# A change to a kernel

A Trainium2 kernel in raw Bass for eight cores. Each change is traced through the code before it is run; then its result is given, and at the end why.

## The inputs

From the reference program:

~~~python
D_MODEL = 2048
BATCH = 8
SEQ = 2048
DEPTH = 2
N_META = 16
MLSTM_W = D_MODEL // 2
CONV_W = D_MODEL - MLSTM_W
MLSTM_HEADS = 4
DV = MLSTM_W // MLSTM_HEADS
DQK = DV // 2
QK_W = MLSTM_HEADS * DQK
CHUNK = 64
CONV_K = 3
D_FF = -(-8 * D_MODEL // (3 * 256)) * 256
GATE_CAP = 15.0
EPS = 1e-6
SPLIT_SIZES = (QK_W, QK_W, MLSTM_W, MLSTM_W, MLSTM_HEADS, MLSTM_HEADS, CONV_W, CONV_W, CONV_W)
D_IN = sum(SPLIT_SIZES)
kernel_name = "hymba_mlstm_shortconv_swiglu"
def setup_inputs(seed: int = 0) -> dict:
    key = jax.random.key(seed)
    ks = jax.random.split(key, 14)
    nrm = lambda k, shape, s: jax.random.normal(k, shape, jnp.float32) * s
    gain = lambda k, shape: 1.0 + 0.02 * jax.random.normal(k, shape, jnp.float32)
    b_i = nrm(ks[4], (DEPTH, MLSTM_HEADS), 0.1)
    b_f = 3.0 + nrm(ks[5], (DEPTH, MLSTM_HEADS), 0.5)
    return {
        "x": nrm(ks[0], (BATCH, SEQ, D_MODEL), 1.0),
        "meta_tokens": nrm(ks[1], (N_META, D_MODEL), 1.0),
        "norm_mix_w": gain(ks[2], (DEPTH, D_MODEL)),
        "w_in": nrm(ks[3], (DEPTH, D_MODEL, D_IN), D_MODEL ** -0.5),
        "b_gates": jnp.concatenate([b_i, b_f], axis=-1),
        "conv_w": nrm(ks[6], (DEPTH, CONV_K, CONV_W), CONV_K ** -0.5),
        "mlstm_norm_w": gain(ks[7], (DEPTH, MLSTM_W)),
        "w_out": nrm(ks[8], (DEPTH, D_MODEL, D_MODEL), D_MODEL ** -0.5),
        "norm_ffn_w": gain(ks[9], (DEPTH, D_MODEL)),
        "w_gate": nrm(ks[10], (DEPTH, D_MODEL, D_FF), D_MODEL ** -0.5),
        "w_up": nrm(ks[11], (DEPTH, D_MODEL, D_FF), D_MODEL ** -0.5),
        "w_down": nrm(ks[12], (DEPTH, D_FF, D_MODEL), D_FF ** -0.5),
        "norm_final_w": gain(ks[13], (D_MODEL,)),
    }
~~~

## The kernel

This version passes the check below.

~~~python
from contextlib import ExitStack
import numpy as np
import concourse.bass as bass
import concourse.mybir as mybir
from concourse.bass_utils import run_bass_kernel_spmd
F32 = mybir.dt.float32
BF16 = mybir.dt.bfloat16
AF = mybir.ActivationFunctionType
ALU = mybir.AluOpType
D = 2048
KC = 16
NH = 4
DQK = 128
DV = 256
DFF = 5632
NX = 1024
NM = 16
T = NX + NM
EPS = 1e-6
GATE_CAP = 15.0
ENGS = ("sync", "scalar", "vector", "gpsimd", "tensor")
C_NMW, C_NFW, C_NFIN, C_MNW, C_CVW, C_BG, NCOLS = 0, 32, 64, 80, 96, 144, 160
FF_BLOCKS = [(0, 15), (15, 15), (30, 14)]
GROUPS = [[(0, 348), (348, 346), (694, 346)], [(0, 512), (512, 512)]]
X_GROUPS = [(NM, 512), (NM + 512, 512)]
SEGS = [0, NM, 348, 512, 528, 694, T]
CHUNKS = [[(0, NM)] + [(NM + 128 * i, 128) for i in range(8)], [(128 * i, 128) for i in range(8)]]
NSLOT = 4
PLANS = [
    [("v", 0), ("qk", 0), ("v", 1), ("qk", 1), ("og", 0), ("conv", 0), ("og", 1), ("qk", 2), ("v", 2), ("og", 2),
     ("conv", 1), ("qk", 3), ("v", 3), ("og", 3), ("conv", 2), ("conv", 3)],
    [("v", 0), ("qk", 0), ("og", 0), ("v", 1), ("qk", 1), ("conv", 0), ("og", 1), ("qk", 2), ("v", 2), ("og", 2),
     ("qk", 3), ("v", 3), ("og", 3), ("conv", 1), ("conv", 2), ("conv", 3)],
]
SLOT_COLS = 256
V0_COLS = SLOT_COLS + 8
class Buf:
    __slots__ = ("name", "w", "rs", "excl")
    def __init__(self, name, excl=False):
        self.name = name
        self.w = None
        self.rs = []
        self.excl = excl
class Op:
    __slots__ = ("eng", "fn", "deps", "dma_key", "signal", "count", "group")
    def __init__(self, eng, fn, dma_key, group):
        self.eng = eng
        self.fn = fn
        self.deps = []
        self.dma_key = dma_key
        self.signal = dma_key is not None
        self.count = None
        self.group = group
class Prog:
    def __init__(self):
        self.ops = {e: [] for e in ENGS}
    def op(self, eng, fn, reads=(), writes=(), dma_key=None, group=None):
        o = Op(eng, fn, dma_key, group)
        deps = {}
        def add(p):
            if p is None:
                return
            if p.eng == "tensor" and eng == "tensor":
                return
            if group is not None and p.group == group:
                return
            deps[id(p)] = p
        for r in reads:
            add(r.w)
            if r.excl:
                for rd in r.rs:
                    if rd.eng != eng:
                        add(rd)
        for w in writes:
            add(w.w)
            for rd in w.rs:
                add(rd)
        for w in writes:
            w.w = o
            w.rs = []
        for r in reads:
            if dma_key is None:
                r.rs = [rd for rd in r.rs if rd.eng != eng or rd.dma_key is not None]
            r.rs.append(o)
        deps.pop(id(o), None)
        o.deps = list(deps.values())
        for p in o.deps:
            p.signal = True
        self.ops[eng].append(o)
        return o
    def dma_keys(self):
        ks = set()
        for e in ENGS:
            for o in self.ops[e]:
                if o.dma_key is not None:
                    ks.add(o.dma_key)
        return sorted(ks)
    def emit(self, sems):
        cnt = {}
        for e in ENGS:
            for o in self.ops[e]:
                if not o.signal:
                    continue
                key = ("dma", o.dma_key) if o.dma_key is not None else ("eng", e)
                cnt[key] = cnt.get(key, 0) + (16 if o.dma_key is not None else 1)
                o.count = (key, cnt[key])
        def run(e):
            def body(engobj):
                seen = {}
                for o in self.ops[e]:
                    need = {}
                    for p in o.deps:
                        k, v = p.count
                        if seen.get(k, 0) >= v:
                            continue
                        if need.get(k, 0) < v:
                            need[k] = v
                    for k, v in need.items():
                        engobj.wait_ge(sems[k], v)
                        seen[k] = v
                    ins = o.fn(engobj)
                    if o.signal:
                        k, v = o.count
                        ins.then_inc(sems[k], 16 if k[0] == "dma" else 1)
            return body
        return {e: run(e) for e in ENGS}
def heads_layout():
    q0, k0, v0, o0, g0, u0, b0, c0 = 0, 512, 1024, 2048, 3072, 3080, 4104, 5128
    def cols_of(base, i, w):
        return np.arange(base + i * w, base + (i + 1) * w)
    def qk(h):
        return np.concatenate([cols_of(q0, h, 128), cols_of(k0, h, 128)])
    def v(h):
        return cols_of(v0, h, 256)
    def og(h):
        return cols_of(o0, h, 256)
    def conv(p):
        a, b = 2 * p, 2 * p + 1
        return [np.concatenate([cols_of(u0, a, 128), cols_of(c0, a, 128)]),
                np.concatenate([cols_of(b0, a, 128), cols_of(u0, b, 128)]),
                np.concatenate([cols_of(c0, b, 128), cols_of(b0, b, 128)])]
    at = {"qk": qk, "v": v, "og": og}
    v0g = np.concatenate([v(0), np.arange(g0, g0 + 8)])
    rest = []
    for kind, i in PLANS[0]:
        if (kind, i) != ("v", 0):
            rest += conv(i) if kind == "conv" else [at[kind](i)]
    return v0g, rest
def build_nc():
    nc = bass.Bass("TRN2", target_bir_lowering=False)
    def din(name, shape):
        return nc.dram_tensor(name, shape, F32, kind="ExternalInput").ap()
    x_d = din("x", [2 * NX, D])
    meta_d = din("meta", [NM, D])
    w_v0_d = din("w_v0", [2, 128, KC * V0_COLS])
    w_in_d = din("w_in", [2, 23, 128, KC * SLOT_COLS])
    w_out_d = din("w_out", [2, 8, 128, KC * SLOT_COLS])
    w_gu_d = din("w_gu", [2, 44, 128, KC * SLOT_COLS])
    w_dn_d = [din(f"w_dn{i}", [2, 8, 128, nb * SLOT_COLS]) for i, (tb, nb) in enumerate(FF_BLOCKS)]
    cols_d = din("cols", [128, NCOLS])
    cst_d = din("cst", [128, 512])
    out_d = nc.dram_tensor("out", [2 * NX, D], F32, kind="ExternalOutput").ap()
    cst_s = [nc.dram_tensor(f"cst_keep{l}", [128, NH * (DV + 1)], F32, kind="Internal").ap() for l in range(2)]
    P = Prog()
    es = ExitStack()
    with es:
        sb = lambda name, shape, dt: es.enter_context(nc.sbuf_tensor(name, shape, dt))
        hT = sb("hT", [128, KC, T], F32)
        hb = sb("hb", [128, KC, T], BF16)
        mx = sb("mx", [128, KC, T], BF16)
        wb = [sb(f"wb{i}", [128, KC * (V0_COLS if i == 0 else SLOT_COLS)], BF16) for i in range(NSLOT)]
        QK_N = 2 * 2 * T
        VT_N = 2 * 9 * (DV + 2)
        qv = sb("qv", [128, QK_N + VT_N], BF16)
        SW = 516
        scr = sb("scr", [128, 3, SW], F32)
        rrow = sb("rrow", [128, T], F32)
        acc = sb("acc", [128, T], F32)
        rcol = sb("rcol", [128, 9], F32)
        ssq = sb("ssq", [128, 9], F32)
        cst = sb("cst_sb", [128, 384], F32)
        cols = sb("cols_sb", [128, NCOLS], F32)
        ident_bf = sb("ident_bf", [128, 128], BF16)
        U_bf = sb("U_bf", [128, 128], BF16)
        eps_col = sb("eps_col", [128, 1], F32)
        one_col = sb("one_col", [128, 1], F32)
        graw = sb("graw", [128, 9, 8], F32)
        gth = sb("gth", [128, 9, 8], F32)
        gli = sb("gli", [128, 9, 4], F32)
        glf = sb("glf", [128, 9, 4], F32)
        gcol = sb("gcol", [128, 9, 4], F32)
        bcol = sb("bcol", [128, 9, 4], F32)
        gres = sb("gres", [128, 9, 4], F32)
        glf3 = sb("glf3", [128, 3, 9, 4], BF16)
        cstate = sb("cstate", [128, NH, DV + 1], F32)
        cbf = sb("cbf", [128, DV + 2], BF16)
        ctail = sb("ctail", [128, 16, 2], F32)
        ebc = sb("ebc", [128, 128], F32)
        tmpm = sb("tmpm", [128, 128], F32)
        atm = sb("atm", [128, 128], F32)
        swt = sb("swt", [128, 128], BF16)
        qtil = sb("qtil", [128, 128], BF16)
        ktil = sb("ktil", [128, 128], BF16)
        hmn = sb("hmn", [128, DV], BF16)
        ep = sb("ep", [128, 8], F32)
        banks = [es.enter_context(nc.psum_tensor(f"bank{i}", [128, 512], F32)) for i in range(8)]
        ident_f = cst[:, 0:128]
        maskneg = cst[:, 128:256]
        ones_f = cst[:, 256:384]
        def grid(name, n, m):
            return [[Buf(f"{name}{i}_{j}") for j in range(m)] for i in range(n)]
        b_hT, b_hb, b_mx = grid("hT", KC, 6), grid("hb", KC, 6), grid("mx", KC, 6)
        b_wb = [Buf(f"wb{i}") for i in range(NSLOT)]
        b_qk, b_vt = [Buf("qk0"), Buf("qk1")], [Buf("vt0"), Buf("vt1")]
        b_scr = [Buf(f"scr{i}") for i in range(3)]
        b_r = [Buf(f"r{g}") for g in range(6)]
        b_acc = [Buf(f"acc{g}") for g in range(6)]
        b_rcol = [Buf(f"rcol{c}") for c in range(9)]
        b_bank = [Buf(f"bank{i}", excl=True) for i in range(8)]
        b_cst, b_cols, b_idb, b_ub, b_eps = Buf("cst"), Buf("cols"), Buf("idb"), Buf("ub"), Buf("eps")
        b_graw, b_gth, b_gli, b_glf, b_gcol, b_bcol, b_gres, b_glf3 = (
            Buf(n) for n in ("graw", "gth", "gli", "glf", "gcol", "bcol", "gres", "glf3"))
        b_cstate = [Buf(f"cst{i}") for i in range(NH)]
        b_keep = [Buf("keep0"), Buf("keep1")]
        b_cbf, b_ctail = Buf("cbf"), [Buf(f"ctail{i}") for i in range(16)]
        b_ebc, b_tmpm, b_atm, b_swt, b_qtil, b_ktil, b_hmn, b_ep = (
            Buf(n) for n in ("ebc", "tmpm", "atm", "swt", "qtil", "ktil", "hmn", "ep"))
        def mm(out, lhsT, rhs, start, stop, reads, writes):
            P.op("tensor", lambda e: e.matmul(out, lhsT=lhsT, rhs=rhs, start=start, stop=stop), reads, writes)
        def tr(out, in_, ident, reads, writes):
            P.op("tensor", lambda e: e.transpose(out, in_, ident), reads, writes)
        def act(out, in_, func, reads, writes, bias=None, scale=None, accum_out=None):
            kw = {}
            if bias is not None:
                kw["bias"] = bias
            if scale is not None:
                kw["scale"] = scale
            if accum_out is not None:
                kw["accum_out"] = accum_out
            P.op("scalar", lambda e: e.activation(out, in_, func, **kw), reads, writes)
        def tt(out, in0, in1, op, reads, writes):
            P.op("vector", lambda e: e.tensor_tensor(out, in0, in1, op), reads, writes)
        def stt(out, in0, scalar, in1, op0, op1, reads, writes):
            P.op("vector", lambda e: e.scalar_tensor_tensor(out, in0, scalar, in1, op0, op1), reads, writes)
        def ts(out, in0, s1, s2, op0, op1, reads, writes):
            if s2 is None:
                P.op("vector", lambda e: e.tensor_scalar(out, in0, s1, None, op0), reads, writes)
            else:
                P.op("vector", lambda e: e.tensor_scalar(out, in0, s1, s2, op0, op1), reads, writes)
        def cp(out, in_, reads, writes, eng="vector"):
            if eng == "scalar":
                act(out, in_, AF.Copy, reads, writes)
            else:
                P.op("vector", lambda e: e.tensor_copy(out, in_), reads, writes)
        def memset(ap, val, writes):
            P.op("vector", lambda e: e.memset(ap, val), (), writes)
        def dma(eng, out, in_, reads, writes, key):
            P.op(eng, lambda e: e.dma_start(out=out, in_=in_), reads, writes, dma_key=key)
        stream = []
        for hf in range(2):
            for l in range(2):
                place, n = {}, 0
                for what in PLANS[0][1:]:
                    place[what] = n
                    n += 3 if what[0] == "conv" else 1
                stream.append((w_v0_d[l], KC * V0_COLS))
                for what in PLANS[l][1:]:
                    for i in range(3 if what[0] == "conv" else 1):
                        stream.append((w_in_d[l, place[what] + i], KC * SLOT_COLS))
                stream += [(w_out_d[l, i], KC * SLOT_COLS) for i in range(8)]
                for bi, (tb, nb) in enumerate(FF_BLOCKS):
                    stream += [(w_gu_d[l, tb + j], KC * SLOT_COLS) for j in range(nb)]
                    stream += [(w_dn_d[bi][l, i], nb * SLOT_COLS) for i in range(8)]
        wst = {"use": 0, "load": 0}
        def wfetch():
            i = wst["load"]
            if i < len(stream):
                s = i % NSLOT
                src, n = stream[i]
                dma("gpsimd", wb[s][:, 0:n], src, (), [b_wb[s]], f"wb{s}")
                wst["load"] = i + 1
        def wuse(width=SLOT_COLS):
            s = wst["use"] % NSLOT
            wst["use"] += 1
            return (lambda k, off, n: wb[s][:, k * width + off:k * width + off + n]), b_wb[s]
        ring = {"i": 0, "set": [0, 1, 2, 3, 4]}
        def next_bank():
            st = ring["set"]
            b = st[ring["i"] % len(st)]
            ring["i"] += 1
            return b
        pend = {"later": [], "steps": None, "credit": 0.0, "rate": 0.0}
        def after(n, fn):
            pend["later"].append([n, fn])
        def run_later(every=False):
            due = []
            for item in pend["later"]:
                item[0] -= 1
                if item[0] <= 0 or every:
                    due.append(item)
            pend["later"] = [i for i in pend["later"] if i not in due]
            for item in due:
                item[1]()
        at = {"og": -1, "qk": -1, "v": -1, "A": -1, "B": -1, "s": 0}
        def step_ready():
            nch, s = len(cur["chunks"]), at["s"]
            if pend["steps"] is None:
                return False
            t0, n = cur["chunks"][(s - 2) % nch]
            ok_c = s < 2 or at["og"] >= len(cur["groups"]) * ((s - 2) // nch) + over(t0, n)[-1]
            ok_b = not 1 <= s <= NH * nch or at["v"] >= (s - 1) // nch
            ok_a = s >= NH * nch or at["qk"] >= s // nch
            return ok_a and ok_b and ok_c
        def run_step():
            if next(pend["steps"], None) is None:
                pend["steps"] = None
            at["s"] += 1
        def steps_until(what, h):
            while at[what] < h:
                assert step_ready()
                run_step()
                pend["credit"] -= 1.0
        def tick(weight=1.0):
            run_later()
            if pend["steps"] is not None:
                pend["credit"] = min(pend["credit"] + pend["rate"] * weight, 3.0)
                while pend["credit"] >= 1.0 and step_ready():
                    pend["credit"] -= 1.0
                    run_step()
        cur = {"hf": 0, "groups": GROUPS[0], "chunks": CHUNKS[0]}
        def segs(t0, n):
            return [i for i in range(len(SEGS) - 1) if t0 < SEGS[i + 1] and SEGS[i] < t0 + n]
        def on(bufs, g):
            return [bufs[i] for i in segs(*cur["groups"][g])]
        def over(t0, n):
            return [g for g, (a, m) in enumerate(cur["groups"]) if t0 < a + m and a < t0 + n]
        def unit(wap, bw, off, src, bsrc, order, g):
            t0, tn = cur["groups"][g]
            b = next_bank()
            for i, k in enumerate(order):
                mm(banks[b][:, 0:tn], wap(k, off, 128), src[:, k, t0:t0 + tn], i == 0, i == len(order) - 1,
                   [bw] + on(bsrc[k], g), [b_bank[b]])
            return b
        ALLK = list(range(KC))
        def norm_row(g):
            t0, tn = cur["groups"][g]
            b = next_bank()
            mm(banks[b][:, 0:tn], ones_f, acc[:, t0:t0 + tn], True, True, [b_cst] + on(b_acc, g), [b_bank[b]])
            act(rrow[:, t0:t0 + tn], banks[b][:, 0:tn], AF.Ln, [b_bank[b], b_eps], on(b_r, g), bias=eps_col[:, 0:1], scale=1.0 / D)
            act(rrow[:, t0:t0 + tn], rrow[:, t0:t0 + tn], AF.Exp, on(b_r, g), on(b_r, g), scale=-0.5)
        def norm_col(g):
            cs = [c for c, (t0, n) in enumerate(cur["chunks"]) if over(t0, n) and over(t0, n)[-1] == g]
            b = next_bank()
            for c in cs:
                t0, n = cur["chunks"][c]
                mm(banks[b][0:n, c:c + 1], acc[:, t0:t0 + n], ones_f[:, 0:1], True, True,
                   [b_cst] + [b_acc[i] for i in segs(t0, n)], [b_bank[b]])
            parts = [[c] for c in cs if cur["chunks"][c][1] < 128] + [[c for c in cs if cur["chunks"][c][1] == 128]]
            for p in parts:
                if not p:
                    continue
                n = cur["chunks"][p[0]][1]
                o, bf = rcol[0:n, p[0]:p[-1] + 1], [b_rcol[c] for c in p]
                act(o, banks[b][0:n, p[0]:p[-1] + 1], AF.Ln, [b_bank[b], b_eps], bf, bias=eps_col[0:n, 0:1], scale=1.0 / D)
                act(o, o, AF.Exp, bf, bf, scale=-0.5)
        def residual(f, g, b, wcol, final):
            t0, tn = cur["groups"][g]
            h = hT[:, f, t0:t0 + tn]
            tt(h, banks[b][:, 0:tn], h, ALU.add, [b_bank[b]], on(b_hT[f], g))
            if wcol is None:
                return
            a = acc[:, t0:t0 + tn]
            if f == 0:
                act(a, h, AF.Square, on(b_hT[f], g), on(b_acc, g))
            else:
                si = (f * len(cur["groups"]) + g) % 3
                sq = scr[:, si, 0:tn]
                act(sq, h, AF.Square, on(b_hT[f], g), [b_scr[si]])
                tt(a, a, sq, ALU.add, [b_scr[si]], on(b_acc, g))
            w = cols[:, wcol + f:wcol + f + 1]
            if final:
                act(h, h, AF.Copy, [b_cols], on(b_hT[f], g), scale=w)
            else:
                act(hb[:, f, t0:t0 + tn], h, AF.Copy, [b_cols] + on(b_hT[f], g), on(b_hb[f], g), scale=w)
        def stage(j):
            return mx[:, 4 * j:4 * j + 4, :].rearrange("p a b -> p (a b)").bitcast(F32), [b for k in range(4 * j, 4 * j + 4) for b in b_mx[k]]
        def qv_stage(j):
            return qv[:, 4096 * j:4096 * (j + 1)].bitcast(F32), b_qk + b_vt
        def fetch_x(hf, c, st, bst, key):
            t0, n = CHUNKS[hf][c]
            if hf == 0 and c == 0:
                src = meta_d[:, :]
            else:
                r0 = hf * NX + 128 * (c - (1 if hf == 0 else 0))
                src = x_d[r0:r0 + 128, :]
            dma("sync", st[0:n, 0:D], src, (), bst, key)
        def load_tile(c, st, bst, wcol):
            t0, n = cur["chunks"][c]
            gs = segs(t0, n)
            junk = scr[:, :, :].rearrange("p a b -> p (a b)").bitcast(BF16)
            act(junk[0:n, 0:D], st[0:n, 0:D], AF.Square, bst, b_scr + [b_rcol[c]], accum_out=ssq[0:n, c:c + 1])
            o = rcol[0:n, c:c + 1]
            act(o, ssq[0:n, c:c + 1], AF.Ln, [b_rcol[c], b_eps], [b_rcol[c]], bias=eps_col[0:n, 0:1], scale=1.0 / D)
            act(o, o, AF.Exp, [b_rcol[c]], [b_rcol[c]], scale=-0.5)
            for kq in range(4):
                b = next_bank()
                for j in range(4):
                    k = 4 * kq + j
                    tr(banks[b][:, n * j:n * j + n], st[0:n, 128 * k:128 * k + 128], ident_f[0:n, 0:n],
                       bst + [b_cst], [b_bank[b]])
                pv = banks[b][:, 0:4 * n].rearrange("p (a b) -> p a b", a=4)
                ks = range(4 * kq, 4 * kq + 4)
                cp(hT[:, 4 * kq:4 * kq + 4, t0:t0 + n], pv, [b_bank[b]], [b_hT[k][g] for k in ks for g in gs],
                   eng="scalar" if kq % 2 else "vector")
                wv = cols[:, wcol + 4 * kq:wcol + 4 * kq + 4].unsqueeze(2).broadcast_to([128, 4, n])
                tt(hb[:, 4 * kq:4 * kq + 4, t0:t0 + n], pv, wv, ALU.mult, [b_bank[b], b_cols],
                   [b_hb[k][g] for k in ks for g in gs])
            if c > 0:
                row_of(c - 1)
        def row_of(c):
            t0, n = cur["chunks"][c]
            gs = segs(t0, n)
            b = next_bank()
            tr(banks[b][:, 0:n], rcol[0:n, c:c + 1].broadcast_to([n, 128]), ident_f[0:n, 0:n], [b_rcol[c], b_cst], [b_bank[b]])
            cp(rrow[:, t0:t0 + n], banks[b][:, 0:n], [b_bank[b]], [b_r[g] for g in gs])
        def store_tile(hf, groups, i, st, bst, key):
            c = i + (1 if hf == 0 else 0)
            t0, n = CHUNKS[hf][c]
            gs = segs(t0, n)
            for kq in range(4):
                b = next_bank()
                for j in range(4):
                    k = 4 * kq + j
                    tr(banks[b][:, 128 * j:128 * j + 128], hT[:, k, t0:t0 + 128], ident_f,
                       [b_hT[k][g] for g in gs] + [b_cst], [b_bank[b]])
                o = st[:, 512 * kq:512 * kq + 512]
                if kq % 2:
                    act(o, banks[b][:, :], AF.Copy, [b_bank[b], b_rcol[c]], bst, scale=rcol[:, c:c + 1])
                else:
                    ts(o, banks[b][:, :], rcol[:, c:c + 1], None, ALU.mult, None, [b_bank[b], b_rcol[c]], bst)
            r0 = hf * NX + 128 * i
            dma("sync", out_d[r0:r0 + 128, :], st[:, 0:D], bst, (), key)
        qk_v = qv[:, 0:QK_N].rearrange("p (h s t) -> p h s t", h=2, s=2)
        vt = qv[:, QK_N:QK_N + VT_N].rearrange("p (h c d) -> p h c d", h=2, c=9)
        def v_unit(h, wap, bw, width, c, l):
            par = h % 2
            steps_until("B", h - 2)
            if c == len(cur["chunks"]) - 1:
                at["v"] = h
            t0, n = cur["chunks"][c]
            gs = segs(t0, n)
            b = next_bank()
            for k in range(KC):
                mm(banks[b][0:n, 0:width], hb[:, k, t0:t0 + n], wap(k, 0, width), k == 0, k == KC - 1,
                   [b_hb[k][g] for g in gs] + [bw], [b_bank[b]])
            act(vt[0:n, par, c, 0:DV], banks[b][0:n, 0:DV], AF.Copy, [b_bank[b], b_rcol[c]], [b_vt[par]],
                scale=rcol[0:n, c:c + 1])
            if width > SLOT_COLS:
                stt(graw[0:n, c, :], banks[b][0:n, DV:DV + 8], rcol[0:n, c:c + 1], cols[0:n, C_BG + 8 * l:C_BG + 8 * l + 8],
                    ALU.mult, ALU.add, [b_bank[b], b_rcol[c], b_cols], [b_graw])
            tick(0.75)
        def qk_units(h, wap, bw, g):
            par = h % 2
            steps_until("A", h - 2)
            if g == len(cur["groups"]) - 1:
                at["qk"] = h
            t0, tn = cur["groups"][g]
            b = unit(wap, bw, 0, hb, b_hb, ALLK, g)
            stt(qk_v[:, par, 0, t0:t0 + tn], banks[b][:, 0:tn], DQK ** -0.5, rrow[:, t0:t0 + tn], ALU.mult, ALU.mult,
                [b_bank[b]] + on(b_r, g), [b_qk[par]])
            tick()
            b = unit(wap, bw, 128, hb, b_hb, ALLK, g)
            tt(qk_v[:, par, 1, t0:t0 + tn], banks[b][:, 0:tn], rrow[:, t0:t0 + tn], ALU.mult, [b_bank[b]] + on(b_r, g), [b_qk[par]])
            tick()
        def og_slot(h):
            wap, bw = wuse()
            for g, (t0, tn) in enumerate(cur["groups"]):
                for j in range(2):
                    b = unit(wap, bw, 128 * j, hb, b_hb, ALLK, g)
                    s = scr[:, 2 - j, 0:tn]
                    tt(s, banks[b][:, 0:tn], rrow[:, t0:t0 + tn], ALU.mult, [b_bank[b]] + on(b_r, g), [b_scr[2 - j]])
                    if j == 1:
                        for jj in range(2):
                            act(mx[:, 2 * h + jj, t0:t0 + tn], scr[:, 2 - jj, 0:tn], AF.Sigmoid, [b_scr[2 - jj]], on(b_mx[2 * h + jj], g))
                        at["og"] = len(cur["groups"]) * h + g
                    tick()
            wfetch()
        def conv_pair(l, hf, p):
            ws = [wuse()]
            for cc in range(2):
                c = 2 * p + cc
                ws.append(wuse())
                at = [(0, 0), (0, 128), (1, 0)] if cc == 0 else [(1, 128), (2, 0), (2, 128)]
                (u_s, u_o), (c_s, c_o), (b_s, b_o) = at
                wc = [cols[:, C_CVW + l * 24 + j * 8 + c:C_CVW + l * 24 + j * 8 + c + 1] for j in range(3)]
                for g, (t0, tn) in enumerate(cur["groups"]):
                    ai = g % 2
                    a, bA = scr[:, ai, :], b_scr[ai]
                    cb, bC = scr[:, 2, 0:tn], b_scr[2]
                    r2, r1 = acc[:, t0:t0 + tn], rrow[:, t0:t0 + tn]
                    b = unit(ws[u_s][0], ws[u_s][1], u_o, hb, b_hb, ALLK, g)
                    if g > 0:
                        pn = cur["groups"][g - 1][1]
                        cp(a[:, 0:2], scr[:, 1 - ai, pn:pn + 2], [b_scr[1 - ai]], [bA])
                    elif hf == 0:
                        memset(a[:, 0:2], 0.0, [bA])
                    else:
                        cp(a[:, 0:2], ctail[:, l * 8 + c, :], [b_ctail[l * 8 + c]], [bA])
                    tt(a[:, 2:2 + tn], banks[b][:, 0:tn], r2, ALU.mult, [b_bank[b]] + on(b_acc, g), [bA])
                    tick()
                    b = unit(ws[c_s][0], ws[c_s][1], c_o, hb, b_hb, ALLK, g)
                    tt(a[:, 2:2 + tn], banks[b][:, 0:tn], a[:, 2:2 + tn], ALU.mult, [b_bank[b]], [bA])
                    tick()
                    b = unit(ws[b_s][0], ws[b_s][1], b_o, hb, b_hb, ALLK, g)
                    ts(cb, a[:, 2:2 + tn], wc[2], None, ALU.mult, None, [bA, b_cols], [bC])
                    stt(cb, a[:, 1:1 + tn], wc[1], cb, ALU.mult, ALU.add, [bA, b_cols], [bC])
                    stt(cb, a[:, 0:tn], wc[0], cb, ALU.mult, ALU.add, [bA, b_cols], [bC])
                    if hf == 0 and g == len(cur["groups"]) - 1:
                        cp(ctail[:, l * 8 + c, :], a[:, tn:tn + 2], [bA], [b_ctail[l * 8 + c]])
                    tt(cb, cb, r1, ALU.mult, on(b_r, g), [bC])
                    tt(mx[:, 8 + c, t0:t0 + tn], banks[b][:, 0:tn], cb, ALU.mult, [b_bank[b], bC], on(b_mx[8 + c], g))
                    tick()
                if cc == 0:
                    wfetch()
            wfetch()
            wfetch()
        def gates_chain():
            act(gth[:, :, :], graw[:, :, :], AF.Tanh, [b_graw], [b_gth], scale=1.0 / GATE_CAP)
            ts(gli[:, :, :], gth[:, :, 0:4], GATE_CAP, None, ALU.mult, None, [b_gth], [b_gli])
            act(glf[:, :, :], gth[:, :, 4:8], AF.Exp, [b_gth], [b_glf], scale=-GATE_CAP)
            act(glf[:, :, :], glf[:, :, :], AF.Ln, [b_glf, b_eps], [b_glf], bias=one_col[:, 0:1])
            ts(glf[:, :, :], glf[:, :, :], -1.0, None, ALU.mult, None, [b_glf], [b_glf])
            ts(glf3[:, 0, :, :], glf[:, :, :], 1.0, None, ALU.mult, None, [b_glf], [b_glf3])
            tt(gres[:, :, :], glf[:, :, :], glf3[:, 0, :, :], ALU.subtract, [b_glf, b_glf3], [b_gres])
            ts(glf3[:, 1, :, :], gres[:, :, :], 1.0, None, ALU.mult, None, [b_gres], [b_glf3])
            tt(gres[:, :, :], gres[:, :, :], glf3[:, 1, :, :], ALU.subtract, [b_glf3], [b_gres])
            ts(glf3[:, 2, :, :], gres[:, :, :], 1.0, None, ALU.mult, None, [b_gres], [b_glf3])
        def gates_sum():
            b = next_bank()
            for c, (t0, n) in enumerate(cur["chunks"]):
                for i3 in range(3):
                    mm(banks[b][0:n, 4 * c:4 * c + 4], U_bf[0:n, 0:n], glf3[0:n, i3, c, :], i3 == 0, i3 == 2,
                       [b_ub, b_glf3], [b_bank[b]])
            nch = len(cur["chunks"])
            c0 = 0
            if cur["chunks"][0][1] < 128:
                n = cur["chunks"][0][1]
                cp(bcol[0:n, 0, :], banks[b][0:n, 0:4], [b_bank[b]], [b_bcol])
                c0 = 1
            cp(bcol[:, c0:nch, :], banks[b][:, 4 * c0:4 * nch].rearrange("p (a b) -> p a b", b=4), [b_bank[b]], [b_bcol])
            tt(gcol[:, 0:nch, :], gli[:, 0:nch, :], bcol[:, 0:nch, :], ALU.subtract, [b_gli, b_bcol], [b_gcol])
        def mlstm_steps(l, hf):
            MBA, MBN, MBC = 5, 6, 7
            bA, bN, bC = b_bank[MBA], b_bank[MBN], b_bank[MBC]
            Bbc_r = banks[MBA][:, 0:128]
            kps_r = banks[MBA][:, 128:192].bitcast(BF16)
            ST_r = banks[MBA][:, 256:384]
            hmT_r = [banks[MBA][:, 384 + 64 * j:448 + 64 * j].bitcast(BF16) for j in range(2)]
            num_r = banks[MBN]
            dC_r = banks[MBC]
            chunks, groups = cur["chunks"], cur["groups"]
            todo = [(h, c) for h in range(NH) for c in range(len(chunks))]
            ns = len(todo)
            if hf > 0:
                cp(cbf[:, 0:DV + 1], cstate[:, 0, :], [b_cstate[0]], [b_cbf], eng="scalar")
            for s in range(ns + 2):
                hasC, hasB, hasA = 0 <= s - 2 < ns, 0 <= s - 1 < ns, s < ns
                if hasB:
                    hB, cB = todo[s - 1]
                    if cB == len(chunks) - 1:
                        at["B"] = hB
                    nB = chunks[cB][1]
                    pB = hB % 2
                    firstB = (hf == 0 and cB == 0)
                    vB = vt[0:nB, pB, cB, 0:DV + 1]
                    if not firstB:
                        mm(num_r[0:nB, 0:DV + 1], qtil[:, 0:nB], cbf[:, 0:DV + 1], True, False, [b_qtil, b_cbf], [bN])
                    mm(num_r[0:nB, 0:DV + 1], swt[0:nB, 0:nB], vB, firstB, True, [b_swt, b_vt[pB]], [bN])
                    mm(dC_r[:, 0:DV + 1], ktil[0:nB, :], vB, True, True, [b_ktil, b_vt[pB]], [bC])
                if hasA:
                    hA, cA = todo[s]
                    if cA == len(chunks) - 1:
                        at["A"] = hA
                    tA, nA = chunks[cA]
                    pA = hA % 2
                    firstA = (hf == 0 and cA == 0)
                    qA, kA = qk_v[:, pA, 0, tA:tA + nA], qk_v[:, pA, 1, tA:tA + nA]
                    tr(Bbc_r[:, 0:nA], bcol[0:nA, cA, hA:hA + 1].broadcast_to([nA, 128]), ident_f[0:nA, 0:nA], [b_bcol, b_cst], [bA])
                    mm(ST_r[0:nA, 0:nA], kA, qA, True, True, [b_qk[pA]], [bA])
                    tr(kps_r[0:nA, :], kA, ident_bf[:, :], [b_qk[pA], b_idb], [bA])
                if hasC:
                    hC, cC = todo[s - 2]
                    tC, nC = chunks[cC]
                    gC = segs(tC, nC)
                    for j in range(2):
                        tr(hmT_r[j][:, 0:nC], hmn[0:nC, 128 * j:128 * j + 128], ident_bf[0:nC, 0:nC], [b_hmn, b_idb], [bA])
                if hasA:
                    stt(tmpm[0:nA, 0:nA], Bbc_r[0:nA, 0:nA], gcol[0:nA, cA, hA:hA + 1], maskneg[0:nA, 0:nA], ALU.add, ALU.add,
                        [bA, b_gcol, b_cst], [b_tmpm])
                if hasB:
                    cst_h = cstate[:, hB, :]
                    if firstB:
                        cp(cst_h, dC_r[:, 0:DV + 1], [bC], [b_cstate[hB]])
                    else:
                        stt(cst_h, cst_h, ebc[:, nB - 1:nB], dC_r[:, 0:DV + 1], ALU.mult, ALU.add, [b_ebc, bC], [b_cstate[hB]])
                if hasA:
                    act(atm[0:nA, 0:nA], tmpm[0:nA, 0:nA], AF.Exp, [b_tmpm], [b_atm])
                    act(ebc[:, 0:nA], Bbc_r[:, 0:nA], AF.Exp, [bA], [b_ebc])
                    tt(swt[0:nA, 0:nA], ST_r[0:nA, 0:nA], atm[0:nA, 0:nA], ALU.mult, [bA, b_atm], [b_swt])
                    ts(ktil[0:nA, :], kps_r[0:nA, :], atm[0:nA, nA - 1:nA], None, ALU.mult, None, [bA, b_atm], [b_ktil])
                if hasB:
                    n = nB
                    act(ep[0:n, 1:2], num_r[0:n, DV:DV + 1], AF.Square, [bN], [b_ep])
                    act(hmn[0:n, :], num_r[0:n, 0:DV], AF.Square, [bN], [b_hmn, b_ep], accum_out=ep[0:n, 0:1])
                    if cB + 1 < len(chunks):
                        cp(cbf[:, 0:DV + 1], cst_h, [b_cstate[hB]], [b_cbf], eng="scalar")
                    elif hf > 0 and hB + 1 < NH:
                        cp(cbf[:, 0:DV + 1], cstate[:, hB + 1, :], [b_cstate[hB + 1]], [b_cbf], eng="scalar")
                if hasC:
                    nw = C_MNW + l * 8 + 2 * hC
                    for j in range(2):
                        o = mx[:, 2 * hC + j, tC:tC + nC]
                        stt(o, hmT_r[j][:, 0:nC], cols[:, nw + j:nw + j + 1], o, ALU.mult, ALU.mult,
                            [bA, b_cols], [b_mx[2 * hC + j][g] for g in gC])
                if hasB:
                    ts(ep[0:n, 2:3], ep[0:n, 1:2], 1.0, EPS, ALU.max, ALU.mult, [b_ep], [b_ep])
                if hasA and not firstA:
                    tt(qtil[:, 0:nA], qA, ebc[:, 0:nA], ALU.mult, [b_qk[pA], b_ebc], [b_qtil])
                if hasB:
                    act(ep[0:n, 4:5], ep[0:n, 0:1], AF.Ln, [b_ep], [b_ep], scale=1.0 / DV, bias=ep[0:n, 2:3])
                    act(ep[0:n, 5:6], ep[0:n, 4:5], AF.Exp, [b_ep], [b_ep], scale=-0.5)
                    act(hmn[0:n, :], num_r[0:n, 0:DV], AF.Copy, [bN, b_ep], [b_hmn], scale=ep[0:n, 5:6])
                yield s
        def square_rows():
            for g, (t0, tn) in enumerate(cur["groups"]):
                r1 = rrow[:, t0:t0 + tn]
                tt(acc[:, t0:t0 + tn], r1, r1, ALU.mult, on(b_r, g), on(b_acc, g))
        def heads_phase(l, hf, loader):
            chunks, groups = cur["chunks"], cur["groups"]
            at.update({"og": -1, "qk": -1, "v": -1, "A": -1, "B": -1, "s": 0})
            n_units = 20 * 2 * len(groups)
            pend["rate"] = (len(chunks) * NH + 2) / (n_units * 0.93)
            if loader is not None:
                v0, qk0, v1, qk1 = wuse(V0_COLS), wuse(), wuse(), wuse()
                nch = len(chunks)
                lag = 3 if hf == 0 else 2
                done = 0
                for i in range(nch + lag):
                    if i < nch:
                        loader(i)
                        if i == lag - 1:
                            memset(vt[:, :, :, DV:DV + 1], 1.0, b_vt)
                    if i == nch:
                        row_of(nch - 1)
                    c = i - lag
                    if c < 0:
                        continue
                    v_unit(0, v0[0], v0[1], V0_COLS, c, l)
                    v_unit(1, v1[0], v1[1], SLOT_COLS, c, l)
                    if c == nch - 1:
                        wfetch()
                        gates_chain()
                        after(3, gates_sum)
                    while done < len(groups) and sum(groups[done]) <= sum(chunks[c]):
                        qk_units(0, qk0[0], qk0[1], done)
                        if done == len(groups) - 1:
                            wfetch()
                            wfetch()
                        qk_units(1, qk1[0], qk1[1], done)
                        done += 1
                wfetch()
                run_later(True)
                square_rows()
                ring["set"] = [0, 1, 2, 3, 4]
                pend["steps"] = mlstm_steps(l, hf)
            else:
                memset(vt[:, :, :, DV:DV + 1], 1.0, b_vt)
                w = wuse(V0_COLS)
                for c in range(len(chunks)):
                    v_unit(0, w[0], w[1], V0_COLS, c, l)
                wfetch()
                gates_chain()
                after(3, gates_sum)
                w = wuse()
                for g in range(len(groups)):
                    qk_units(0, w[0], w[1], g)
                wfetch()
                run_later(True)
                square_rows()
                pend["steps"] = mlstm_steps(l, hf)
                pend["rate"] *= 40 / 44.0
            def qk_slot(h):
                w = wuse()
                for g in range(len(groups)):
                    qk_units(h, w[0], w[1], g)
                wfetch()
            def v_slot(h):
                w = wuse()
                for c in range(len(chunks)):
                    v_unit(h, w[0], w[1], SLOT_COLS, c, l)
                wfetch()
            do = {"qk": qk_slot, "v": v_slot, "og": og_slot, "conv": lambda i: conv_pair(l, hf, i)}
            for kind, i in PLANS[l][4 if loader is not None else 2:]:
                do[kind](i)
            while pend["steps"] is not None:
                run_step()
            pend["credit"] = 0.0
        MIXK = list(range(8, KC)) + list(range(8))
        def outproj_phase(l):
            ng = len(cur["groups"])
            for s in range(8):
                wap, bw = wuse()
                for ft in range(2):
                    f = 2 * s + ft
                    for g in range(ng):
                        b = unit(wap, bw, 128 * ft, mx, b_mx, MIXK, g)
                        residual(f, g, b, C_NFW + 16 * l, False)
                        if f == KC - 1:
                            after(2, lambda g=g: norm_row(g))
                        tick()
                wfetch()
        def ffn_phase(l, nxt):
            groups = cur["groups"]
            ng = len(groups)
            wcol, final, finish = nxt
            ring["set"] = list(range(8))
            si = 0
            for bi, (tb, nb) in enumerate(FF_BLOCKS):
                for j in range(nb):
                    wap, bw = wuse()
                    for g, (t0, tn) in enumerate(groups):
                        s, bS = scr[:, si, 0:tn], b_scr[si]
                        si = (si + 1) % 3
                        r1 = rrow[:, t0:t0 + tn]
                        b = unit(wap, bw, 0, hb, b_hb, ALLK, g)
                        tick()
                        tt(s, banks[b][:, 0:tn], r1, ALU.mult, [b_bank[b]] + on(b_r, g), [bS])
                        act(s, s, AF.Silu, [bS], [bS])
                        b = unit(wap, bw, 128, hb, b_hb, ALLK, g)
                        tick()
                        tt(s, banks[b][:, 0:tn], s, ALU.mult, [b_bank[b]], [bS])
                        tt(mx[:, j, t0:t0 + tn], s, r1, ALU.mult, [bS] + on(b_r, g), on(b_mx[j], g))
                    wfetch()
                last = bi == len(FF_BLOCKS) - 1
                for sl in range(8):
                    wap, bw = wuse()
                    for ft in range(2):
                        f = 2 * sl + ft
                        for g in range(ng):
                            b = unit(wap, bw, 128 * ft, mx, b_mx, list(range(nb)), g)
                            residual(f, g, b, wcol if last else None, final)
                            if last and f == KC - 1:
                                after(2, lambda g=g: finish(g))
                            tick()
                    wfetch()
        dma("sync", cst[:, :], cst_d[:, 0:384], (), [b_cst], "c_cst")
        dma("sync", cols[:, :], cols_d[:, :], (), [b_cols], "c_cols")
        for c in range(4):
            st, bst = stage(c)
            fetch_x(0, c, st, bst, f"st{c}")
        for i in range(NSLOT):
            wfetch()
        dma("gpsimd", ident_bf[:, :], cst_d[:, 0:128], (), [b_idb], "c_idb")
        dma("gpsimd", U_bf[:, :], cst_d[:, 384:512], (), [b_ub], "c_ub")
        memset(bcol[:, :, :], 0.0, [b_bcol])
        memset(eps_col[:, :], EPS, [b_eps])
        memset(one_col[:, :], 1.0, [b_eps])
        memset(graw[:, :, :], 0.0, [b_graw])
        def both(g):
            norm_row(g)
            norm_col(g)
        for hf in range(2):
            groups0, chunks0 = GROUPS[hf - 1], CHUNKS[hf - 1]
            cur["hf"], cur["groups"], cur["chunks"] = hf, GROUPS[hf], CHUNKS[hf]
            def loader(c, hf=hf):
                if hf == 0:
                    st, bst = stage(c % 4)
                    load_tile(c, st, bst, C_NMW)
                    if c + 4 < len(CHUNKS[0]):
                        fetch_x(0, c + 4, st, bst, f"st{c % 4}")
                    return
                so, bso = stage(2 + c % 2)
                store_tile(0, GROUPS[0], c, so, bso, f"so{c % 2}")
                if c < 2:
                    st, bst = qv_stage(c)
                else:
                    st, bst = stage(c % 2)
                load_tile(c, st, bst, C_NMW)
                if c == 0:
                    for i in (2, 3):
                        st, bst = stage(i % 2)
                        fetch_x(1, i, st, bst, f"st{i % 2}")
                elif c >= 2 and c + 2 < len(CHUNKS[1]):
                    fetch_x(1, c + 2, st, bst, f"st{c % 2}")
            for l in range(2):
                if hf == 1:
                    dma("sync", cstate[:, :, :].rearrange("p a b -> p (a b)"), cst_s[l][:, :], [b_keep[l]], b_cstate, "ckl")
                if l == 0:
                    ring["set"] = list(range(8))
                heads_phase(l, hf, loader if l == 0 else None)
                if hf == 0:
                    dma("sync", cst_s[l][:, :], cstate[:, :, :].rearrange("p a b -> p (a b)"), b_cstate, [b_keep[l]], "cks")
                if hf == 0 and l == 1:
                    for c in range(2):
                        st, bst = qv_stage(c)
                        fetch_x(1, c, st, bst, f"qs{c}")
                if hf == 0 and l == 1:
                    cur["groups"] = X_GROUPS
                outproj_phase(l)
                if l == 0:
                    ffn_phase(l, (C_NMW + 16, False, both))
                else:
                    ffn_phase(l, (C_NFIN, True, norm_col))
                if l == 0:
                    ring["set"] = [0, 1, 2, 3, 4]
            run_later(True)
        for i in range(8):
            so, bso = stage(i % 4)
            store_tile(1, GROUPS[1], i, so, bso, f"se{i % 4}")
        b_fin = [Buf("fin_act"), Buf("fin_dve")]
        act(ep[0:1, 6:7], one_col[0:1, 0:1], AF.Copy, [b_eps], [b_fin[0]])
        memset(ep[0:1, 7:8], 0.0, [b_fin[1]])
        ends = [b for j in range(4) for b in stage(j)[1]]
        P.op("sync", lambda e: None, b_fin + b_wb + b_bank, ends)
        sems = {}
        for e in ENGS:
            sems[("eng", e)] = es.enter_context(nc.semaphore(f"s_{e}"))
        for k in P.dma_keys():
            sems[("dma", k)] = es.enter_context(nc.semaphore(f"d_{k}"))
        bodies = P.emit(sems)
        with nc.Block() as block:
            block.sync(bodies["sync"])
            block.scalar(bodies["scalar"])
            block.vector(bodies["vector"])
            block.gpsimd(bodies["gpsimd"])
            block.tensor(bodies["tensor"])
    return nc
def host_tables(norm_mix_w, norm_ffn_w, norm_final_w, mlstm_norm_w, conv_w, b_gates):
    cols = np.zeros((128, NCOLS), np.float32)
    for l in range(2):
        cols[:, C_NMW + 16 * l:C_NMW + 16 * l + 16] = np.asarray(norm_mix_w[l], np.float32).reshape(16, 128).T
        cols[:, C_NFW + 16 * l:C_NFW + 16 * l + 16] = np.asarray(norm_ffn_w[l], np.float32).reshape(16, 128).T
        cols[:, C_MNW + 8 * l:C_MNW + 8 * l + 8] = np.asarray(mlstm_norm_w[l], np.float32).reshape(8, 128).T
        for j in range(3):
            cols[:, C_CVW + 24 * l + 8 * j:C_CVW + 24 * l + 8 * j + 8] = np.asarray(conv_w[l, j], np.float32).reshape(8, 128).T
        cols[:, C_BG + 8 * l:C_BG + 8 * l + 8] = np.broadcast_to(np.asarray(b_gates[l], np.float32)[None, :], (128, 8))
    cols[:, C_NFIN:C_NFIN + 16] = np.asarray(norm_final_w, np.float32).reshape(16, 128).T
    cst = np.zeros((128, 512), np.float32)
    s = np.arange(128)[:, None]
    t = np.arange(128)[None, :]
    cst[:, 0:128] = np.eye(128, dtype=np.float32)
    cst[:, 128:256] = np.where(s <= t, 0.0, -30000.0).astype(np.float32)
    cst[:, 256:384] = 1.0
    cst[:, 384:512] = (s <= t).astype(np.float32)
    return cols, cst
def slots_of(w, kn):
    n = w.shape[1] // SLOT_COLS
    return np.ascontiguousarray(w.reshape(kn, 128, n, SLOT_COLS).transpose(2, 1, 0, 3).reshape(n, 128, kn * SLOT_COLS))
def weight_layout(w_in, w_out, w_gate, w_up, w_down):
    v0g, rest = heads_layout()
    order = np.concatenate(rest)
    gu = np.stack([np.asarray(w_gate, np.float32).reshape(2, D, 44, 128), np.asarray(w_up, np.float32).reshape(2, D, 44, 128)], axis=3)
    gu = gu.reshape(2, D, 44 * SLOT_COLS)
    w = {
        "w_v0": np.ascontiguousarray(np.stack([w_in[l][:, v0g].reshape(KC, 128, V0_COLS).transpose(1, 0, 2).reshape(128, -1) for l in range(2)])),
        "w_in": np.stack([slots_of(w_in[l][:, order], KC) for l in range(2)]),
        "w_out": np.stack([slots_of(w_out[l], KC) for l in range(2)]),
        "w_gu": np.stack([slots_of(gu[l], KC) for l in range(2)]),
    }
    for i, (tb, nb) in enumerate(FF_BLOCKS):
        w[f"w_dn{i}"] = np.stack([slots_of(w_down[l][128 * tb:128 * (tb + nb)], nb) for l in range(2)])
    return w
_NC_CACHE = {}
def kernel(x, meta_tokens, norm_mix_w, w_in, b_gates, conv_w, mlstm_norm_w, w_out,
           norm_ffn_w, w_gate, w_up, w_down, norm_final_w):
    x = np.asarray(x, np.float32)
    cols, cst = host_tables(np.asarray(norm_mix_w), np.asarray(norm_ffn_w), np.asarray(norm_final_w),
                            np.asarray(mlstm_norm_w), np.asarray(conv_w), np.asarray(b_gates))
    if "nc" not in _NC_CACHE:
        _NC_CACHE["nc"] = build_nc()
    nc = _NC_CACHE["nc"]
    shared = weight_layout(np.asarray(w_in, np.float32), np.asarray(w_out, np.float32), w_gate, w_up,
                           np.asarray(w_down, np.float32))
    shared.update({"meta": np.ascontiguousarray(np.asarray(meta_tokens, np.float32)), "cols": cols, "cst": cst})
    in_maps = [dict(shared, x=np.ascontiguousarray(x[b])) for b in range(8)]
    res = run_bass_kernel_spmd(nc, in_maps, core_ids=list(range(8)))
    return np.stack([np.asarray(r["out"], np.float32) for r in res.results], axis=0)
~~~

## The check

Each version is built for the chip and then run in the instruction-level simulator with its race detector on. The run must end, and the outputs must be finite and agree with the reference within bounds. A version can fail by a data race, a semaphore race, a deadlock, NaN or inf, wrong values, a read of memory that it has not written, or a refusal by the build. The simulator fills memory that was never written with NaN and refuses most reads of bytes that still belong to an earlier tile.

## Change 1, to the kernel above

~~~diff
--- before.py
+++ after.py
@@ -27,7 +27,7 @@
 CHUNKS = [[(0, NM)] + [(NM + 128 * i, 128) for i in range(8)], [(128 * i, 128) for i in range(8)]]
 NSLOT = 4
 PLANS = [
-    [("v", 0), ("qk", 0), ("v", 1), ("qk", 1), ("og", 0), ("conv", 0), ("og", 1), ("qk", 2), ("v", 2), ("og", 2),
+    [("v", 0), ("v", 1), ("qk", 0), ("qk", 1), ("og", 0), ("conv", 0), ("og", 1), ("qk", 2), ("v", 2), ("og", 2),
      ("conv", 1), ("qk", 3), ("v", 3), ("og", 3), ("conv", 2), ("conv", 3)],
     [("v", 0), ("qk", 0), ("og", 0), ("v", 1), ("qk", 1), ("conv", 0), ("og", 1), ("qk", 2), ("v", 2), ("og", 2),
      ("qk", 3), ("v", 3), ("og", 3), ("conv", 1), ("conv", 2), ("conv", 3)],
@@ -386,14 +386,14 @@
             return mx[:, 4 * j:4 * j + 4, :].rearrange("p a b -> p (a b)").bitcast(F32), [b for k in range(4 * j, 4 * j + 4) for b in b_mx[k]]
         def qv_stage(j):
             return qv[:, 4096 * j:4096 * (j + 1)].bitcast(F32), b_qk + b_vt
-        def fetch_x(hf, c, st, bst, key):
+        def fetch_x(hf, c, st, bst, key, eng="sync"):
             t0, n = CHUNKS[hf][c]
             if hf == 0 and c == 0:
                 src = meta_d[:, :]
             else:
                 r0 = hf * NX + 128 * (c - (1 if hf == 0 else 0))
                 src = x_d[r0:r0 + 128, :]
-            dma("sync", st[0:n, 0:D], src, (), bst, key)
+            dma(eng, st[0:n, 0:D], src, (), bst, key)
         def load_tile(c, st, bst, wcol):
             t0, n = cur["chunks"][c]
             gs = segs(t0, n)
@@ -641,30 +641,31 @@
             n_units = 20 * 2 * len(groups)
             pend["rate"] = (len(chunks) * NH + 2) / (n_units * 0.93)
             if loader is not None:
-                v0, qk0, v1, qk1 = wuse(V0_COLS), wuse(), wuse(), wuse()
+                v0, v1, qk0, qk1 = wuse(V0_COLS), wuse(), wuse(), wuse()
                 nch = len(chunks)
-                lag = 3 if hf == 0 else 2
+                lag0, lag = (1, 2) if hf == 0 else (2, 2)
                 done = 0
                 for i in range(nch + lag):
                     if i < nch:
                         loader(i)
-                        if i == lag - 1:
+                        if i == 1:
                             memset(vt[:, :, :, DV:DV + 1], 1.0, b_vt)
                     if i == nch:
                         row_of(nch - 1)
+                    if 0 <= i - lag0 < nch:
+                        v_unit(0, v0[0], v0[1], V0_COLS, i - lag0, l)
                     c = i - lag
                     if c < 0:
                         continue
-                    v_unit(0, v0[0], v0[1], V0_COLS, c, l)
                     v_unit(1, v1[0], v1[1], SLOT_COLS, c, l)
                     if c == nch - 1:
+                        wfetch()
                         wfetch()
                         gates_chain()
                         after(3, gates_sum)
                     while done < len(groups) and sum(groups[done]) <= sum(chunks[c]):
                         qk_units(0, qk0[0], qk0[1], done)
                         if done == len(groups) - 1:
-                            wfetch()
                             wfetch()
                         qk_units(1, qk1[0], qk1[1], done)
                         done += 1
@@ -757,7 +758,7 @@
         dma("sync", cols[:, :], cols_d[:, :], (), [b_cols], "c_cols")
         for c in range(4):
             st, bst = stage(c)
-            fetch_x(0, c, st, bst, f"st{c}")
+            fetch_x(0, c, st, bst, f"st{c}", "sync" if c % 2 == 0 else "scalar")
         for i in range(NSLOT):
             wfetch()
         dma("gpsimd", ident_bf[:, :], cst_d[:, 0:128], (), [b_idb], "c_idb")
~~~

### Trace

1. The hunks in diff order.
 - `PLANS[0]`: ("v",1) moves ahead of ("qk",0). It touches the weight order on the host (`heads_layout`), `place` and `stream`, and slots wb1 and wb2.
 - `fetch_x`: a new argument `eng="sync"` goes to `dma`. It touches the staging areas in mx and qv and the keys `st*` and `qs*`.
 - `heads_phase`: the `wuse` order is v0, v1, qk0, qk1. `lag0, lag` is (1, 2) for half 0 and (2, 2) for half 1. The memset of vt's ones column runs at i == 1. `v_unit(0, ...)` moves ahead by one trip in half 0. One `wfetch` moves to the c == nch-1 block.
 - Start of the program: `fetch_x(0, c, ...)` for c = 1 and 3 is issued from scalar, with keys st1 and st3.

2. Plan order: does each slot hold the columns that its user expects? `rest` follows `PLANS[0]`, so w_in index 0 is v1, 1 is qk0, 2 is qk1. `place` is computed from `PLANS[0][1:]` by the same rule, and layer 1 looks its entries up by `place[what] + i`. The stream starts v0, v1, qk0, qk1, which are slots 0, 1, 2, 3, equal to the new `wuse` order. `PLANS[l][4:]` still skips exactly those four. One layer uses 1 + 23 + 8 + 44 + 24 = 100 entries, a multiple of 4, so v0 with its 264-wide rows always lands in the wide wb0. This closes.

3. Refills: is a slot refilled before its last use is recorded? At c == nch-1 both v_unit(0, last) and v_unit(1, last) have been recorded. The two `wfetch` calls load slots 0 and 1. The last qk group satisfies `sum(groups[done]) <= sum(chunks[c])` only at the last chunk (1040 <= 1040 in half 0, 1024 <= 1024 in half 1). After `qk_units(0, ..., last)` one `wfetch` loads slot 2. The `wfetch` after the loop loads slot 3, after qk1. The count is four, as before, and each refill waits on recorded readers through `b_wb[s]`. This closes.

4. Lag in half 0: nch = 9 and lag = 2, so i runs 0..10.
 - i = 0: loader(0) only.
 - i = 1: loader(1), memset, v_unit(0, c=0). rcol 0 and hb of chunk 0 were written by load_tile(0).
 - i = 5: loader(5), v_unit(0, c=4), v_unit(1, c=3). Chunk 3 ends at 16 + 384 = 400, so group 0 (end 348) is due by then. Its rrow columns come from row_of(0..3), and load_tile(5) has called row_of(4).
 - i = 9: row_of(8), then v_unit(0, c=8), v_unit(1, c=7).
 - i = 10: v_unit(1, c=8), `gates_chain`, then the remaining qk groups.
 `graw` is complete before `gates_chain`. `at["v"]` goes 0 and then 1. Half 1 with (2, 2) keeps its old trips.

5. Ones column: the memset at i = 1 comes before the first v_unit in both halves. In half 1 it still follows loader(1), the last reader of the qv stage, and its write to `b_vt` adds those readers. The v_unit copies write only columns 0:DV. This closes.

6. PSUM in this phase: the ring has eight banks and every access is recorded on `b_bank[b]`. These Bufs are `excl`, so scalar and vector reads of one bank are ordered, and a later TensorE write adds both readers. The Trainium skill's PSUM page calls for ordering engines by bank. The reordering of units alters only which bank each takes.

7. The scalar DMAs: are they legal? The Trainium skill's DMA page allows plain loads from SP or ACT as HWDGE. Each is an SBUF write of [128, 2048] fp32 from x_d without cast. They are the first two scalar ops and have no deps, so they issue at once.

8. Semaphore values for these DMAs. `emit` numbers the increments in this order:
 `for e in ENGS:` / `for o in self.ops[e]:` / `cnt[key] = cnt.get(key, 0) + (16 if o.dma_key is not None else 1)` / `o.count = (key, cnt[key])`,
 with `ENGS = ("sync", "scalar", ...)`. The key is `("dma", o.dma_key)` and does not hold the engine. All sync ops of a key are therefore numbered before any scalar op of that key. Question: does any sync DMA share st1 or st3 with the scalar ones?
 In half 0, `fetch_x(0, c + 4, st, bst, f"st{c % 4}")` takes the default sync for c = 0..4. That gives chunk 5 on st1 and chunk 7 on st3. In half 1, tiles 3, 5 and 7 use st1.

9. The numbers for st1: sync chunk 5 gets 16, then half-1 tiles 3, 5 and 7 get 32, 48 and 64. The scalar fetch of chunk 1, the first in time, gets 80. For st3: sync chunk 7 gets 16, and the scalar fetch of chunk 3 gets 32.

10. Follow load_tile(1). Its first op is the scalar Square of `st[0:n, 0:D]` with `bst` read. `add(r.w)` gives the scalar DMA. The only same-engine skip is for tensor, so the dep stays. `run` emits `engobj.wait_ge(sems[k], v)` with k = st1, v = 80. The chip-side value is 16 once chunk 1 has landed.

11. Can the other 64 arrive? The next increment of st1 belongs to the sync fetch of chunk 5. It writes the same `bst`, and its deps include the readers in load_tile(1): the scalar Square and the TensorE transposes. The transposes of load_tile(1) read `bst` as well and wait for st1 >= 80 themselves. The Square sits behind its own wait of 80. So chunk 5's DMA waits on instructions that wait for its increment. The half-1 DMAs on st1 come later still in the sync queue. The cycle has no exit on any schedule.

12. load_tile(0) is unaffected: st0 is all sync, and its first fetch is numbered 16. The run therefore gets through chunk 0 and stops when scalar and tensor reach chunk 1. Vector and gpsimd then stall on them, and sync on the wait for st1 >= 80 ahead of chunk 5's fetch. st3 has the same cycle at load_tile(3), with 32 awaited and 16 present.

13. Might a race be met instead? st1 gets one increment of 16 before the stall, and no wait on st1 with a lower value is passed before then. Chunk 5's fetch would be the first op to wait for less than its true order, but it also waits for st1 >= 80 through `add(w.w)`. No unordered access or premature pass occurs before the stall.

14. Weighing: the reorder of plan, slots, lag and memset closes. The move of two fetches to scalar breaks the numbering in `emit`, where one key is now spread over two engines and counted in engine order. The expected outcome is a hang at load_tile(1), with st1 at 16 against a wait for 80, certain on every schedule.

Verdict before the run: it deadlocks (chance of passing: 2 in 100).

### Result

The version deadlocked.

~~~text
DeadlockException: Deadlock detected!
simulate(): machine quiescent with 5 timeline(s) still parked — deadlock:
  Core 0: SP waits for an instruction of its own.
  Core 0: SP is stuck at I-54 (EventSemaphore, just before kernel.py:258): d_st1 (Sem120) is 16 and must be >= 80. SP I-57 (DMACopy, kernel.py:258) would add 16, but comes 3 instructions after this wait, on the same engine; 3 more instructions would add to it.
  Core 0: ACT is stuck at I-161 (EventSemaphore, just before kernel.py:240): d_st1 (Sem120) is 16 and must be >= 80. SP I-57 (DMACopy, kernel.py:258) would add 16, but comes 3 instructions after I-54, where SP is stuck; 3 more instructions would add to it.
  Core 0: PL is stuck at I-14287 (EventSemaphore, just before kernel.py:258): s_tensor (Sem104) is 4 and must be >= 99. PE I-15498 (Matmult, kernel.py:231) would add 1, but comes 4 instructions after I-15494, where PE is stuck; 3530 more instructions would add to it.
  Core 0: DVE is stuck at I-5214 (EventSemaphore, just before kernel.py:254): s_tensor (Sem104) is 4 and must be >= 5. PE I-15498 (Matmult, kernel.py:231) would add 1, but comes 4 instructions after I-15494, where PE is stuck; 3530 more instructions would add to it.
  Core 0: PE is stuck at I-15494 (EventSemaphore, just before kernel.py:231): d_st1 (Sem120) is 16 and must be >= 80. SP I-57 (DMACopy, kernel.py:258) would add 16, but comes 3 instructions after I-54, where SP is stuck; 3 more instructions would add to it.
~~~

## Trying a fix

Steps 8 to 11 found this fault. ACT at I-161 and PE at I-15494 hold `d_st1` at 16 against 80, and SP waits likewise at I-54 before its own I-57. A repair must give every key one issuing engine; separate `si` keys for the opening fetches do so and cure st3 too.

~~~diff
--- before.py
+++ after.py
@@ -759,5 +759,5 @@
         for c in range(4):
             st, bst = stage(c)
-            fetch_x(0, c, st, bst, f"st{c}", "sync" if c % 2 == 0 else "scalar")
+            fetch_x(0, c, st, bst, f"si{c}", "sync" if c % 2 == 0 else "scalar")
         for i in range(NSLOT):
             wfetch()
~~~

Each opening fetch is now alone on its semaphore, so its readers wait for 16. The keys st0 to st3 belong to sync only and are numbered in issue order; `bst` still makes chunk 5 wait for chunk 1's DMA and readers. Four semaphores are added to fewer than forty. The shorter lag was never run past chunk 0, but its refills, rows and gates close when recounted, so a pass is likely. Chance of passing: 94 in 100.

The patched version passed the check.

The run confirms that the deadlock is gone in the simulator (the patched version was not run on a chip). The patch cures the fault and gives up no part of the change, at the price of four semaphores. "A repair must give every key one issuing engine" is too strong: numbering a key's DMAs in recorded order in `emit` would also do, since each waits for the one before it through `bst`. The shorter lag was not tested alone.

## Why change 1 failed

The rule comes from the code of `emit`: a DMA key is numbered engine by engine, so its counts are true only if one engine issues all of its DMAs, or if engine order agrees with issue order. Before the change every key had one issuing engine. The counts are fixed in the program, so a chip would hang too (not run). The Trainium skill's page on debugging hangs names an unsatisfiable set of semaphore waits as a cause.

The trace in hindsight. The verdict was right, and steps 8 to 11 decided it.

Step 13 is false in "Chunk 5's fetch would be the first op to wait for less than its true order". That fetch waits for 80. The first ops whose recorded value is too low are the readers in load_tile(5), with 16; since `seen` for st1 is 80 on their engines after load_tile(1), `emit` gives them no wait on st1 at all. They come behind the stall, so the conclusion of step 13 holds.

Step 1 is false in "moves ahead by one trip in half 0", read against the version before the change: the old lag there was 3 and `lag0` is 1, so `v_unit(0, ...)` runs two trips earlier. It is `v_unit(1, ...)` that moves by one. The trips listed in step 4 are right.

The st3 fault of step 12 was not reached in the failing run; the patched version has it removed, since si3 has one increment. The passing run agrees, for the simulator, with the closings of steps 2 to 6 on slots, lag, memset and banks, though it tested none of them alone.

To carry over. When a DMA moves to another engine but keeps its semaphore key, check whether the builder numbers increments per engine or in issue order, and compare each recorded wait value with the increments that its DMA and those before it on the key have made by then: a value above that sum can hang, and one below it can pass too early.
